# A change to a kernel

A Trainium2 kernel in raw Bass for eight cores. Each change is traced through the code before it is run; then its result is given, and at the end why.

## The inputs

From the reference program:

~~~python
D_MODEL = 1024
BATCH = 32
SEQ = 2048
DEPTH = 1
HEAD_DIM = 64
N_HEADS = D_MODEL // HEAD_DIM
NSA_HEADS = N_HEADS // 2
SB_HEADS = N_HEADS - NSA_HEADS
NSA_KV_GROUPS = 2
NSA_REP = NSA_HEADS // NSA_KV_GROUPS
CMP_BLOCK = 32
CMP_STRIDE = 16
CMP_HIDDEN = 256
SEL_BLOCK = 64
SEL_TOP = 8
SEL_QBLK = 32
WINDOW = 512
QBLK = 128
N_BUCKETS = 32
MAX_DISTANCE = 128
D_FF = 2816
CONV_WIDTH = 3
EPS = 1e-6
NEG_INF = -1e30
FORCED_BONUS = 1e6
NSA_WIDTH = NSA_HEADS * HEAD_DIM
SB_WIDTH = SB_HEADS * HEAD_DIM
KV_WIDTH = NSA_KV_GROUPS * HEAD_DIM
GATE_WIDTH = NSA_HEADS * 3
IN_SPLIT_SIZES = (NSA_WIDTH, KV_WIDTH, KV_WIDTH, KV_WIDTH, KV_WIDTH, KV_WIDTH, KV_WIDTH,
                  GATE_WIDTH, SB_WIDTH, SB_WIDTH, SB_WIDTH)
IN_COLS = sum(IN_SPLIT_SIZES)
def setup_inputs(seed: int = 0) -> dict:
    key = jax.random.key(seed)
    ks = jax.random.split(key, 24)
    f32 = jnp.float32
    L = DEPTH
    def normal(k, shape, scale):
        return jax.random.normal(k, shape, f32) * scale
    def gain(k, shape):
        return 1.0 + 0.02 * jax.random.normal(k, shape, f32)
    return {
        'x': normal(ks[0], (BATCH, SEQ, D_MODEL), 1.0),
        'norm1_w': gain(ks[1], (L, D_MODEL)),
        'w_in': normal(ks[2], (L, D_MODEL, IN_COLS), D_MODEL ** -0.5),
        'cmp_pos_k': normal(ks[3], (L, CMP_BLOCK, HEAD_DIM), 0.1),
        'cmp_pos_v': normal(ks[4], (L, CMP_BLOCK, HEAD_DIM), 0.1),
        'cmp_k_w1': normal(ks[5], (L, CMP_BLOCK * HEAD_DIM, CMP_HIDDEN), (CMP_BLOCK * HEAD_DIM) ** -0.5),
        'cmp_k_w2': normal(ks[6], (L, CMP_HIDDEN, HEAD_DIM), CMP_HIDDEN ** -0.5),
        'cmp_v_w1': normal(ks[7], (L, CMP_BLOCK * HEAD_DIM, CMP_HIDDEN), (CMP_BLOCK * HEAD_DIM) ** -0.5),
        'cmp_v_w2': normal(ks[8], (L, CMP_HIDDEN, HEAD_DIM), CMP_HIDDEN ** -0.5),
        'gate_b': normal(ks[9], (L, GATE_WIDTH), 0.01),
        'nsa_out_norm_w': gain(ks[10], (L, NSA_WIDTH)),
        'sb_out_norm_w': gain(ks[11], (L, SB_WIDTH)),
        'w_out': normal(ks[12], (L, D_MODEL, D_MODEL), D_MODEL ** -0.5),
        'norm2_w': gain(ks[13], (L, D_MODEL)),
        'w_up': normal(ks[14], (L, D_MODEL, 2 * D_FF), D_MODEL ** -0.5),
        'conv_w': normal(ks[15], (L, CONV_WIDTH, 2 * D_FF), CONV_WIDTH ** -0.5),
        'conv_b': normal(ks[16], (L, 2 * D_FF), 0.01),
        'w_down': normal(ks[17], (L, D_FF, D_MODEL), D_FF ** -0.5),
        'rel_bias': normal(ks[18], (N_BUCKETS, NSA_HEADS), 0.1),
        'final_norm_w': gain(ks[19], (D_MODEL,)),
    }
~~~

## The kernel

This version passes the check below. Parts that the changes do not touch are left out, as marked.

~~~python
import numpy as np
from contextlib import ExitStack
import concourse.bass as bass
import concourse.mybir as mybir
from concourse.bass_utils import run_bass_kernel_spmd
F32 = mybir.dt.float32
BF16 = mybir.dt.bfloat16
AF = mybir.ActivationFunctionType
ALU = mybir.AluOpType
AX = mybir.AxisListType
T = 2048
D = 1024
DFF = 2816
NCORE = 8
NEG = -30000.0
EPS = 1e-6
ENGS = ['pe', 'act', 'dve', 'pool', 'sp']
CH = 4096
NWS = 5
class Task:
    def __init__(self, eng, prio, grp, cost, r, w, ops):
        self.eng, self.prio, self.grp, self.cost, self.r, self.w, self.ops = eng, prio, grp, cost, r, w, ops
        self.nbytes = 0
def _hpush(h, x):
    h.append(x)
    i = len(h) - 1
    while i > 0:
        p = (i - 1) // 2
        if h[p] <= h[i]:
            break
        h[p], h[i] = h[i], h[p]
        i = p
# ... lines 33 to 130 left out
class Sched:
    def __init__(self):
        self.prog = {e: [] for e in ENGS}
        self.cnt = {e: 0 for e in ENGS}
        self.seen = {e: {} for e in ENGS}
        self.lastw = {}
        self.readers = {}
        self.dcnt = {}
        self.targets = {e: set() for e in ENGS}
        self.rec = None
        self.prio = 0.0
        self.grp = 0
    def _collect(self, r, w):
        deps = set()
        for k in r:
            deps.update(self.lastw.get(k, ()))
        for k in w:
            deps.update(self.lastw.get(k, ()))
            deps.update(self.readers.get(k, ()))
        return deps
# ... lines 151 to 165 left out
    def _record(self, opid, r, w):
        for k in r:
            self.readers.setdefault(k, set()).add(opid)
        for k in w:
            self.lastw[k] = {opid}
            self.readers[k] = set()
    def brk(self):
        self.grp += 1
    def fence(self, old, new):
        if self.rec is not None:
            self.rec.append(Task('fence', self.prio, self.grp, 0.0, set(), set(old) | set(new), [(tuple(old), tuple(new))]))
            return
        deps = self._collect((), list(old) + list(new))
        for k in new:
            self.lastw[k] = set(deps)
            self.readers[k] = set()
# ... lines 182 to 197 left out
    def dma(self, eng, out, in_, slot, r=(), w=(), nbytes=262144):
        if self.rec is not None:
            t = Task(eng, self.prio, self.grp, 0.55 if eng == 'pool' else 0.06, set(r), set(w), [(out, in_, slot, r, w)])
            t.nbytes = nbytes
            self.rec.append(t)
            self.brk()
            return
        waits = self._waits(eng, self._collect(r, w))
        n = self.dcnt.get(slot, 0) + 1
        self.dcnt[slot] = n
        src = ('dma', slot)
        self.prog[eng].append((waits, (lambda e, o=out, i=in_: e.dma_start(out=o, in_=i)), (src, n)))
        self._record((src, n), r, w)
    def flush(self):
# ... lines 212 to 236 left out
    def emit(self, nc, st):
        sems = {}
        def getsem(key):
            if key not in sems:
                sems[key] = st.enter_context(nc.semaphore("s%d" % len(sems)))
            return sems[key]
# ... lines 243 to 246 left out
        def wait_of(src, v):
            if isinstance(src, tuple):
                return getsem(src), 16 * v
            k = rank[src][v]
            return getsem((src, k // CH)), k % CH + 1
# ... lines 252 to 266 left out
        def run(name, e):
            for ws, fn, inc in plan[name]:
                for (s, v) in ws:
                    e.wait_ge(s, v)
                if fn is not None:
                    ins = fn(e)
                    if inc is not None:
                        ins.then_inc(inc[0], inc[1])
        block = st.enter_context(nc.Block())
        @block.tensor
        def _(e):
            run('pe', e)
        @block.scalar
        def _(e):
            run('act', e)
        @block.vector
        def _(e):
            run('dve', e)
        @block.gpsimd
        def _(e):
            run('pool', e)
        @block.sync
        def _(e):
            run('sp', e)
class Arena:
    def __init__(self, t, nelem_bf16):
        self.t = t
        self.n = nelem_bf16
        self.off = 0
        self.peak = 0
    def mark(self):
        return self.off
    def release(self, m):
        self.off = m
# ... lines 301 to 322 left out
def _t5_bucket_np(dist):
    n = np.maximum(dist, 0)
    nf = np.maximum(n, 1).astype(np.float32)
    lb = 16 + (np.log(nf / 16.0) / np.log(8.0) * 16.0).astype(np.int32)
    lb = np.minimum(lb, 31)
    return np.where(n < 16, n, lb)
def _win_chunks():
    ch = []
    for c in range(4):
        ch.append(list(range(128 * c, 128 * c + 128)))
    for g in range(2):
        ch.append(list(range(512 + 64 * g, 576 + 64 * g)) + list(range(640 + 64 * g, 704 + 64 * g)))
    ch.append(list(range(768, 896)))
    ch.append(list(range(1024, 1152)))
    for c in range(8):
        ch.append(list(range(1304 + 128 * c, 1304 + 128 * c + 128)))
    return ch
TA_COLS = list(range(896, 1024)) + list(range(1152, 1280)) + list(range(1280, 1304))
TB_COLS = list(range(2328, 2840))
# ... lines 342 to 406 left out
    cp = np.stack([cw[0], cw[1], cw[2], cb], axis=1).reshape(44, 128, 4).transpose(1, 0, 2)
# ... lines 408 to 410 left out
def build_program(nseq):
    nc = bass.Bass("TRN2", target_bir_lowering=False)
    S = Sched()
    dr = {}
    def din(name, shape):
        dr[name] = nc.dram_tensor(name, list(shape), F32, kind="ExternalInput").ap()
        return dr[name]
# ... lines 418 to 450 left out
    out_d = nc.dram_tensor("out", [nseq, T, D], F32, kind="ExternalOutput").ap()
    st = ExitStack()
    NEL = 106000
    arena_t = st.enter_context(nc.sbuf_tensor("arena", [128, NEL], BF16))
    A = Arena(arena_t, NEL)
    PSA = st.enter_context(nc.psum_tensor("ps", [128, 8, 512], F32))
    PS = [PSA[:, i, :] for i in range(8)]
    def psf(b):
        return PS[b]
    def psb(b):
        return PS[b].bitcast(BF16)
    def nel(ap):
        k = 1
        for q_ in ap.shape[1:]:
            k *= q_
        return k
    def mm(out, lhsT, rhs, start, stop, r, w, skip=False, half=False):
        c_ = max(0.07, 0.00043 * nel(out)) * (0.5 if half else 1.0)
        S.op('pe', lambda e, o=out, l=lhsT, rr=rhs, s0=start, s1=stop, sk=skip: e.matmul(o, lhsT=l, rhs=rr, start=s0, stop=s1, skip_group_check=sk), r=r, w=w, cost=c_)
    def tp(out, in_, idn, r, w):
        S.op('pe', lambda e, o=out, i=in_, d=idn: e.transpose(o, i, d), r=r, w=w, cost=0.12)
    def act(out, in_, func, r, w, bias=None, scale=None, accum=None, eng='act'):
        kw = {}
        if bias is not None:
            kw['bias'] = bias
        if scale is not None:
            kw['scale'] = scale
        if accum is not None:
            kw['accum_out'] = accum
        S.op('act', lambda e, o=out, i=in_, f=func, k=kw: e.activation(out=o, in_=i, func=f, **k), r=r, w=w, cost=0.18 + 0.00084 * nel(out) + (0.2 if accum is not None else 0.0))
    def vcost(eng, out, *ins):
        per = 0.0021 if eng == 'pool' else (0.00053 if all(q_.dtype == BF16 for q_ in (out,) + ins) else 0.00106)
        return 0.16 + per * nel(out)
    def tt(eng, out, in0, in1, op, r, w):
        S.op(eng, lambda e, o=out, a=in0, b=in1, p=op: e.tensor_tensor(out=o, in0=a, in1=b, op=p), r=r, w=w, cost=vcost(eng, out, in0, in1))
    def ts(eng, out, in0, s1, s2, op0, op1, r, w):
        if s2 is None:
            S.op(eng, lambda e, o=out, a=in0, s=s1, p=op0: e.tensor_single_scalar(out=o, in_=a, scalar=s, op=p), r=r, w=w, cost=vcost(eng, out, in0))
        else:
            S.op(eng, lambda e, o=out, a=in0, x1=s1, x2=s2, p0=op0, p1=op1: e.tensor_scalar(out=o, in0=a, scalar1=x1, scalar2=x2, op0=p0, op1=p1), r=r, w=w, cost=vcost(eng, out, in0))
    def stt(eng, out, in0, scalar, in1, op0, op1, r, w):
        S.op(eng, lambda e, o=out, a=in0, s=scalar, b=in1, p0=op0, p1=op1: e.scalar_tensor_tensor(out=o, in0=a, scalar=s, in1=b, op0=p0, op1=p1), r=r, w=w, cost=vcost(eng, out, in0))
    def cp(eng, out, in_, r, w):
        if eng == 'act':
            S.op('act', lambda e, o=out, i=in_: e.copy(out=o, in_=i), r=r, w=w, cost=0.18 + 0.00084 * nel(out))
        else:
            S.op(eng, lambda e, o=out, i=in_: e.tensor_copy(out=o, in_=i), r=r, w=w, cost=vcost(eng, out, in_))
    def rsq(vec, scale, key):
        act(vec, vec, AF.Ln, [key], [key], bias=EPS, scale=scale)
        act(vec, vec, AF.Exp, [key], [key], scale=-0.5)
    def run_pipeline(items, lags):
        n = len(items)
        L = max(lags)
        for s_ in range(n + L):
            for j_, lag in enumerate(lags):
                k = s_ - lag
                if 0 <= k < n:
                    items[k][j_]()
    def run_sched(items):
        ev = {}
        for k, stages in enumerate(items):
            for (lag, prio, fn) in stages:
                ev.setdefault(k + lag, []).append((prio, k, len(ev), fn))
        for s_ in sorted(ev):
            for e_ in sorted(ev[s_], key=lambda q: q[:2]):
                e_[3]()
    def memset(eng, ap, val, w):
        S.op(eng, lambda e, a=ap, v=val: e.memset(a, v), r=(), w=w, cost=0.1 + 0.0005 * nel(ap))
    def recip(v, key):
        S.op('dve', lambda e, v=v: e.reciprocal(out=v, in_=v), r=[key], w=[key], cost=0.17 + 0.0011 * nel(v))
    def reduce_add(out, in_, r, w):
        S.op('dve', lambda e, o=out, i=in_: e.tensor_reduce(out=o, in_=i, axis=AX.X, op=ALU.add), r=r, w=w, cost=0.16 + 0.00106 * nel(in_))
    ident = A.alloc([128], BF16)
# ... lines 524 to 527 left out
    strict = A.alloc([128], BF16)
    wincorr = A.alloc([128], BF16)
    band = A.alloc([224], BF16)
    patc = A.alloc([8, 512], BF16)
    addc = A.alloc([16, 32], F32)
    corr = A.alloc([8, 256], BF16)
    vcA = A.alloc([2, 97], BF16)
    b31c = A.alloc([8], F32)
# ... lines 536 to 538 left out
    onormw = A.alloc([512], F32)
    w2k = A.alloc([2, 128], BF16)
    w2v = A.alloc([2, 64], BF16)
    cbrow = A.alloc([256], F32)
# ... lines 543 to 545 left out
    S.rec = []
    S.prio = 1.0
    def ld(eng, dst, src, slot, wkey):
        S.dma(eng, dst, src, slot=slot, r=ld_after, w=wkey if isinstance(wkey, list) else [wkey], nbytes=512 * nel(dst))
    ld_after = []
    vck = [('vc', Q) for Q in range(4)]
    S.prio = -2.0
    ld('pool', ident, cid_d, 'c0', 'ident')
    ld('sp', normw1, n1_d[0:1, :].partition_broadcast(128), 'c10', 'normw1')
    S.prio = 1.0
# ... lines 556 to 558 left out
    def init_late():
        ld_after.append(('ub0', 1))
        S.prio = 1.0
        init_consts()
        S.prio = 0.0
    m0 = A.mark()
    corg = A.alloc([8, 256], F32)
    patg = A.alloc([8, 512], F32)
    cmk = A.alloc([256], F32)
    pmk = A.alloc([512], F32)
    posT = A.alloc([32], BF16)
    posB = A.alloc([32, 64], BF16)
    m0e = A.mark()
    A.release(m0)
    def init_consts():
        ld('sp', b31c, b31_d[0:1, :].partition_broadcast(128), 'c17', 'b31c')
        ld('pool', wincorr, cwc_d, 'c3', 'wincorr')
        ld('pool', band[0:42], cbd_d, 'c4', 'band')
        ld('sp', addc.rearrange("p a b -> p (a b)"), cadd_d, 'c5', 'addc')
        ld('pool', vcA[:, 0, 65:97], covl_d, 'c6', vck)
        ld('pool', vcA[:, 1, 65:97], covl_d, 'c7', vck)
        ld('sp', onormw, on_d[0:1, 0:512].partition_broadcast(128), 'c13', 'onormw')
        ld('pool', w2k.rearrange("p a b -> p (a b)"), w2k_d.rearrange("p a b -> p (a b)"), 'c14', 'w2k')
        ld('pool', w2v.rearrange("p a b -> p (a b)"), w2v_d.rearrange("p a b -> p (a b)"), 'c15', 'w2v')
        ld('pool', posT, posT_d, 'c16', 'posT')
        ld('sp', corg.rearrange("p a b -> p (a b)"), cor_d.rearrange("p a b -> p (a b)"), 'c18', 'corg')
        ld('sp', cmk, ccm_d, 'c23', 'cmk')
        ld('sp', patg[0:42].rearrange("p a b -> p (a b)"), pat_d.rearrange("p a b -> p (a b)"), 'c19', 'patg')
        ld('sp', pmk[0:42], cpm_d, 'c24', 'pmk')
        for h in range(8):
            stt('dve', corr[:, h, :], corg[:, h, :], b31c[:, h:h + 1], cmk, ALU.subtract, ALU.add, ['corg', 'b31c', 'cmk'], ['corr'])
        for h in range(8):
            stt('dve', patc[0:42, h, :], patg[0:42, h, :], b31c[0:42, h:h + 1], pmk[0:42], ALU.subtract, ALU.add, ['patg', 'b31c', 'pmk'], ['patc'])
        cp('dve', posB, posT.unsqueeze(2).to_broadcast([128, 32, 64]), ['posT'], ['posB'])
        S.prio = 2.0
        ld('pool', tri, ctri_d, 'c1', 'tri')
        ld('pool', trix, ctrx_d, 'c20', 'trix')
        ld('pool', strict, cstr_d, 'c2', 'strict')
        ld('sp', ones2, cone_d, 'c21', 'ones2')
        ld('sp', onormT, onT_d, 'c22', 'onormT')
        ld('sp', convp.rearrange("p a b -> p (a b)"), cp_d.rearrange("p a b -> p (a b)"), 'c9', 'convp')
    S.prio = -1.0
# ... lines 601 to 606 left out
    def w_load(src):
        k = wstate['issued']
        S.dma('pool', ws[k % NWS], src, slot='ws%d' % (k % NWS), w=[('ws', k % NWS)], nbytes=262144)
        wstate['issued'] = k + 1
    def w_issue():
        k = wstate['mlp']
        if k < len(mlp_plan):
            wstate['mlp'] = k + 1
            w_load(mlp_plan[k])
    def w_get():
        k = wstate['next']
        wstate['next'] = k + 1
        assert k < wstate['issued']
        return ws[k % NWS].rearrange("p (a b) -> p a b", a=8), ('ws', k % NWS)
    lo64, hi64 = slice(0, 64), slice(64, 128)
    groups = {}
    def buf(group, shape, dtype, keys):
        o0 = A.off
        ap = A.alloc(shape, dtype)
        groups.setdefault(group, []).append((o0, A.off, list(keys)))
        return ap
    live = [(m0, m0e, ['corg', 'patg', 'cmk', 'pmk', 'posT', 'posB'])]
    def claim(group):
        for (o0, o1, keys) in groups[group]:
# ... lines 631 to 647 left out
    qa = buf('att1', [8, 512], BF16, ['qa', ('qm', 0), ('qm', 1)])
    ksA = buf('att1', [2, 2048], BF16, ['ksM'] + [('ks', Q) for Q in R4])
    kwA = buf('att1', [2, 2, 512], BF16, [('kw', 0), ('kw', 1)])
    kcvcT = buf('att1', [16, 33, 2], BF16, ['kcvc', 'kch'])
    kcmpT = buf('att1', [2, 128], BF16, [('kc', Q) for Q in R4])
# ... lines 653 to 657 left out
    PT = [buf('n', [2, 512], BF16, [('PT', k)]) for k in range(4)]
# ... lines 659 to 682 left out
    geluT = buf('c', [2, 128], BF16, ['geluT'])
# ... lines 684 to 733 left out
    def fbank(ring):
        pos['f'] += 1
        return ring[pos['f'] % len(ring)]
    def evac(eng, dst, src, scale, rk, wk):
        if eng == 'act':
            act(dst, src, AF.Copy, rk, wk, scale=scale)
        else:
            ts('dve', dst, src, scale, None, ALU.mult, None, rk, wk)
    def chain(bk, n, l_fn, r_fn, rk):
        for dc in range(8):
            if dc == 4:
                S.brk()
                S.prio += 1.0
            mm(psf(bk)[:, 0:n], l_fn(dc), r_fn(dc), dc == 0, dc == 7, rk, [('ps', bk)])
        S.brk()
    def proj_F(Q, ch, ring, engs, parts):
        def go():
            w_load(win_d[ch].rearrange("p a b -> p (a b)"))
            wch, wk = w_get()
            bk = fbank(ring)
            chain(bk, 512, lambda dc: wch[:, dc, :], lambda dc: uT[:, dc, :], [wk, 'uT'])
            eng = engs[pos['f'] % len(engs)]
            for (dst, src, scale, keyw) in parts:
                evac(eng, dst, src(psf(bk)), scale, [('ps', bk)], [keyw])
        return go
    def norm1_units(b, Q, ring):
        units = []
        for il in range(4):
            def mk(il=il):
                i = 4 * Q + il
                xb, kx = xb4[il % 2], ('xb4', il % 2)
                ub, ku = ub3[il % 2], ('ub', il % 2)
                if Q == 0:
                    xb, kx = xb0[il % 3], ('xb0', il % 3)
                    ub, ku = ub0[il % 2], ('ub0', il % 2)
                kr = ('rstd', i)
                rc = rstd[:, i:i + 1]
                def go():
                    S.dma('sp', xb, x_d[b, 128 * i:128 * i + 128, :], slot='y%d' % (il % 3 if Q == 0 else 4 + il % 2), w=[kx], nbytes=524288)
                    if Q <= 1:
                        act(ub, xb, AF.Square, [kx], [ku, kr], accum=rc)
                    else:
                        tt('dve', xsq, xb, xb, ALU.mult, [kx], ['xsq'])
                        reduce_add(rc, xsq, ['xsq'], [kr])
                    rsq(rc, 1.0 / D, kr)
                    stt('dve', ub, xb, rc, normw1, ALU.mult, ALU.mult, [kx, kr, 'normw1'], [ku])
                    bk = fbank(ring)
                    S.brk()
                    for dc in range(8):
                        tp(psb(bk)[:, dc * 128:(dc + 1) * 128], ub[:, dc * 128:(dc + 1) * 128], ident, [ku, 'ident'], [('ps', bk)])
                    S.brk()
                    cp('dve', uT[:, :, 128 * il:128 * il + 128], psb(bk).rearrange("p (a b) -> p a b", a=8), [('ps', bk)], ['uT'])
                return go
            units.append(mk())
        return units
    def projn_units(Q, ring, engs):
        units = []
        for c in range(4):
            units.append(proj_F(Q, c, ring, engs, [(qa[0:64, 2 * c + e, :], (lambda p, e=e: p[64 * e:64 * e + 64, :]), 0.125, 'qa') for e in range(2)]))
        for g in range(2):
            units.append(proj_F(Q, 4 + g, ring, engs, [(kcvcT[:, :, 1:33, g].rearrange("p j n -> p n j"), (lambda p: p.rearrange("p (n j) -> p n j", j=16)), 1.0, 'kcvc')]))
        units.append(proj_F(Q, 6, ring, engs, [(ksA[0:64, g, 512 * Q:512 * Q + 512], (lambda p, g=g: p[64 * g:64 * g + 64, :]), 1.0, ('ks', Q)) for g in range(2)]))
        units.append(proj_F(Q, 7, ring, engs, [(kwA[0:64, g, Q % 2, :], (lambda p, g=g: p[64 * g:64 * g + 64, :]), 1.0, ('kw', Q % 2)) for g in range(2)]))
        for il in range(4):
            def mk(il=il):
                i = 4 * Q + il
                def go():
                    bk = fbank(ring)
                    chain(bk, 280, lambda dc: uT[:, dc, 128 * il:128 * il + 128], lambda dc: wta[:, dc, :], ['wta', 'uT'])
                    cp('dve', vAll[:, i, :, :, 0:64], psf(bk)[:, 0:256].rearrange("p (v g d) -> p v g d", v=2, g=2), [('ps', bk)], [('va', Q)])
                    tt('dve', gT[:, i, :], psf(bk)[:, 256:280], gateb, ALU.add, [('ps', bk), 'gateb'], [('gT', Q)])
                    if il == 3:
                        gv = gT[:, 4 * Q:4 * Q + 4, :]
                        act(gv, gv, AF.Exp, [('gT', Q)], [('gT', Q)], scale=-1.0)
                        ts('dve', gv, gv, 1.0, None, ALU.add, None, [('gT', Q)], [('gT', Q)])
                        recip(gv, ('gT', Q))
                return go
            units.append(mk())
        return units
    def comp_units(Q, ring):
        w1_, w1k = (w1s0, 'w1s0') if Q == 0 else (w1sb, 'w1sb')
        def c0():
            S.dma('pool', w1_.rearrange("p a b -> p (a b)"), w1_d.rearrange("p a b -> p (a b)"), slot=w1k, w=[w1k], nbytes=2097152)
        def c1():
            bk = fbank(ring)
            for i in range(32):
# ... lines 820 to 822 left out
                for kv in range(2):
                    rows = slice(64 * kv, 64 * kv + 64)
                    mm(psf(bk)[rows, 0:256], kcvcT[rows, i % 16, i // 16:i // 16 + 32, :].rearrange("p n g -> p (n g)"), w1_[rows, i, :], i == 0, i == 31, [w1k, 'kcvc', 'kch'], [('ps', bk)], skip=True, half=True)
            S.brk()
            if Q < 3:
                cp('dve', kcvcT[:, :, 0, :], kcvcT[:, :, 32, :], ['kcvc'], ['kch'])
            tt('dve', gx, psf(bk)[:, 0:256], cbrow, ALU.add, [('ps', bk), 'cbrow'], ['gx'])
            tt('dve', gt_, gx, gx, ALU.mult, ['gx'], ['gt'])
# ... lines 831 to 833 left out
            ts('dve', gt_, gt_, 1.0, None, ALU.add, None, ['gt'], ['gt'])
            recip(gt_, 'gt')
            tt('dve', gel, gx, gt_, ALU.mult, ['gx', 'gt'], ['gel'])
        def c2():
            bk = fbank(ring)
            for hcc in range(2):
                tp(psb(bk)[:, 128 * hcc:128 * hcc + 128], gel[:, 128 * hcc:128 * hcc + 128], ident, ['gel', 'ident'], [('ps', bk)])
            S.brk()
            cp('dve', geluT.rearrange("p a b -> p (a b)"), psb(bk)[:, 0:256], [('ps', bk)], ['geluT'])
        def c3():
            bk = fbank(ring)
            for hcc in range(2):
                mm(psf(bk)[0:64, 0:64], w2k[:, hcc, 0:64], geluT[:, hcc, 0:64], hcc == 0, hcc == 1, ['w2k', 'geluT'], [('ps', bk)], skip=True)
            S.brk()
            cp('dve', kcmpT[0:64, :, 32 * Q:32 * Q + 32], psf(bk)[0:64, 0:64].rearrange("p (n g) -> p g n", g=2), [('ps', bk)], [('kc', Q)])
            if Q == 0:
                memset('dve', kcmpT[0:64, :, 0:1], 0.0, [('kc', 0)])
        def c4():
            bk = fbank(ring)
            for g in range(2):
                for hcc in range(2):
                    mm(psf(bk)[0:32, 64 * g:64 * g + 64], geluT[:, hcc, 64 + g:128:2], w2v[:, hcc, :], hcc == 0 and g == 0, hcc == 1, ['w2v', 'geluT'], [('ps', bk)], skip=True)
            S.brk()
            cp('dve', vcA[32 * Q:32 * Q + 32, :, 0:64], psf(bk)[0:32, 0:128].rearrange("p (g d) -> p g d", g=2), [('ps', bk)], [('vc', Q)])
            if Q == 0:
                memset('dve', vcA[0:1, :, 0:64], 0.0, [('vc', 0)])
        return [c0, c1, c2, c3, c4]
    def projs_units(Q, ring, engs):
        def w0():
            S.dma('pool', wtb.rearrange("p a b -> p (a b)"), wtb_d.rearrange("p a b -> p (a b)"), slot='wtb', w=['wtb'], nbytes=1048576)
        units = [w0]
        for il in range(4):
            def mk(il=il):
                i = 4 * Q + il
                def go():
                    bk = fbank(ring)
                    chain(bk, 512, lambda dc: uT[:, dc, 128 * il:128 * il + 128], lambda dc: wtb[:, dc, :], ['wtb', 'uT'])
                    cp(engs[pos['f'] % len(engs)], vS[:, i, :], psf(bk), [('ps', bk)], [('vs', Q)])
                return go
            units.append(mk())
        return units
    def projqk_units(Q, hps, ring, engs):
        units = []
        for c in hps:
            units.append(proj_F(Q, 8 + c, ring, engs, [(qsT[:, c, :], (lambda p: p), 0.125, ('qs', c))]))
            units.append(proj_F(Q, 12 + c, ring, engs, [(ksbT[:, c, 512 * Q:512 * Q + 512], (lambda p: p), 1.0, ('kb', Q, c))]))
        return units
    st_ = {'f': 0}
    def zslot():
        pos['z'] += 1
        return 2 * (pos['z'] % 2)
    OB = 4
    okeys = [('ps', 4), ('ps', 5)]
    def finalize(g, rp, branch, Q):
        on, kon = onsa2[g], ('onsa', g)
# ... lines 889 to 891 left out
        OO = PSA[:, OB:OB + 2, :].rearrange("p e (a c) -> p e a c", a=4)
        h0 = 4 * g + 2 * rp
        ts('dve', rd, OO[:, :, :, 64], 1e-30, None, ALU.max, None, okeys, [('rd', f)])
        recip(rd, ('rd', f))
        gv = gT.rearrange("p a (h b) -> p b h a", b=3)[:, branch, h0:h0 + 2, 4 * Q:4 * Q + 4]
        tt('dve', sc, rd, gv, ALU.mult, [('rd', f), ('gT', Q)], [('sc', f)])
        ov = on.rearrange("p (a r) d -> p r a d", a=4)[:, 2 * rp:2 * rp + 2, :, :]
        scb = sc.unsqueeze(3).to_broadcast([128, 2, 4, 64])
        if branch == 0:
            tt('dve', impS[g][:, 2 * rp:2 * rp + 2, :, :], OO[:, :, :, 65:97], rd.unsqueeze(3).to_broadcast([128, 2, 4, 32]), ALU.mult, okeys + [('rd', f)], [('imp', g)])
        if branch == 2:
            tt('dve', ov, OO[:, :, :, 0:64], scb, ALU.mult, okeys + [('sc', f)], [kon])
        else:
            tt('dve', tm, OO[:, :, :, 0:64], scb, ALU.mult, okeys + [('sc', f)], [('tm', f)])
            tt('dve', ov, ov, tm, ALU.add, [('tm', f), kon], [kon])
    def topk(g, Q, ring):
# ... lines 908 to 910 left out
        for tl in range(4):
            S.op('dve', lambda e, tl=tl, sc_=sc_: e.max(out=top8[:, tl, :], in_=sc_[:, tl, :]), r=[ksc], w=['top8'], cost=0.2)
        ts('dve', thr, top8[:, :, 7], -5e29, None, ALU.max, None, ['top8'], ['thr'])
        tt('dve', negm[g], sc_, thr.unsqueeze(2).to_broadcast([128, 4, 32]), ALU.is_lt, [ksc, 'thr'], [('negm', g)])
        bk = fbank(ring)
        S.brk()
        for tl in range(4):
            tp(psb(bk)[0:32, tl * 128:tl * 128 + 128], negm[g][:, tl, :], ident, [('negm', g), 'ident'], [('ps', bk)])
        S.brk()
        cp('dve', qa[64:96, 4 * g:4 * g + 4, :], psb(bk)[0:32, 0:512].unsqueeze(1).to_broadcast([32, 4, 512]), [('ps', bk)], [('qm', g)])
    def headnorm(g, Q, ring):
        on, kon = onsa2[g], ('onsa', g)
# ... lines 923 to 926 left out
        tt('dve', nmb[g], sqt.rearrange("p (a r) d -> p a (r d)", a=4),
           onormw[:, 256 * g:256 * g + 256].unsqueeze(1).to_broadcast([128, 4, 256]), ALU.mult, ['sqt', 'onormw'], [('nm', g)])
        bk = fbank(ring)
        S.brk()
        for cc in range(2):
            for tl in range(4):
                tp(psb(bk)[:, 512 * cc + 128 * tl:512 * cc + 128 * tl + 128], nmb[g][:, tl, 128 * cc:128 * cc + 128], ident, [('nm', g), 'ident'], [('ps', bk)])
        S.brk()
        cp('act', mixT[:, 2 * g:2 * g + 2, 512 * Q:512 * Q + 512], psb(bk).rearrange("p (a b) -> p a b", a=2), [('ps', bk)], [('mix', Q)])
    def at(p0, lag):
        S.brk()
        S.prio = p0 + lag
    def cmp_item(Q, g, rp, k_, ring):
        def go(p0):
            zb = zslot()
            zk = [('ps', zb), ('ps', zb + 1)]
            pt, pk = PT[k_ % 4], ('PT', k_ % 4)
            nv = 32 * Q + 32
            hh = [4 * g + 2 * rp, 4 * g + 2 * rp + 1]
            kck = [('kc', q_) for q_ in range(Q + 1)]
            at(p0, 0)
            for e in range(2):
                mm(psf(zb + e)[0:nv, :], kcmpT[0:64, g, 0:nv], qa[0:64, hh[e], :], True, False, kck + ['qa'], [zk[e]])
            for e in range(2):
                mm(psf(zb + e)[0:nv, :], band[0:42, 96 - 32 * Q:96 - 32 * Q + nv], patc[0:42, hh[e], :], False, True, ['band', 'patc'], [zk[e]])
            act(pt[0:nv], PSA[0:nv, zb:zb + 2, :], AF.Exp, zk, [pk])
            at(p0, 2)
            for e in range(2):
                O = psf(OB + e).rearrange("p (a c) -> p a c", a=4)
                for tl in range(4):
                    mm(O[:, tl, 0:97], pt[0:nv, e, 128 * tl:128 * tl + 128], vcA[0:nv, g, :], tl == 0, tl == 3, [pk] + [('vc', q_) for q_ in range(Q + 1)], [okeys[e]], skip=True)
            at(p0, 2)
            finalize(g, rp, 0, Q)
            if rp == 1:
                at(p0, 4)
                topk(g, Q, ring)
        return go
    def att_item(Q, g, rp, branch, segs, first, last, k_, ring):
        def go(p0):
            zb = zslot()
            zk = [('ps', zb), ('ps', zb + 1)]
            pt, pk = PT[k_ % 4], ('PT', k_ % 4)
            hh = [4 * g + 2 * rp, 4 * g + 2 * rp + 1]
            lo = 128 * min(sg[1] for sg in segs)
            hi = 128 * (max(sg[2] for sg in segs) + 1)
            at(p0, 0)
            for e in range(2):
                ops = []
                for (c, t0, t1) in segs:
                    if branch == 1:
                        kT, kk = ksA[0:96, g, 128 * c:128 * c + 128], [('ks', c // 4), 'ksM']
                    else:
                        kT, kk = kwA[0:96, g, c // 4 % 2, 128 * (c % 4):128 * (c % 4) + 128], [('kw', c // 4 % 2)]
                    ops.append((kT, qa[0:96, hh[e], 128 * t0:128 * t1 + 128], 128 * t0, 128 * t1 + 128, kk + ['qa', ('qm', g)]))
                for (c, t0, t1) in segs:
                    a0, a1 = max(t0, c - 4 * Q), min(t1, c + 1 - 4 * Q)
                    if a0 <= a1:
                        o0 = a0 + 4 * Q - c
                        ops.append((ident, corr[:, hh[e], 128 * o0:128 * o0 + 128 * (a1 - a0 + 1)], 128 * a0, 128 * a1 + 128, ['ident', 'corr']))
                    if branch == 2 and t0 <= c + 4 - 4 * Q <= t1:
                        tw = c + 4 - 4 * Q
                        ops.append((ident, wincorr, 128 * tw, 128 * tw + 128, ['ident', 'wincorr']))
                for n_, (l_, r_, c0, c1, kk) in enumerate(ops):
                    mm(psf(zb + e)[:, c0:c1], l_, r_, n_ == 0, n_ == len(ops) - 1, kk, [zk[e]], skip=True)
            act(pt[:, :, lo:hi], PSA[:, zb:zb + 2, lo:hi], AF.Exp, zk, [pk])
            at(p0, 2)
            st0 = first
            for e in range(2):
                O = psf(OB + e).rearrange("p (a c) -> p a c", a=4)
                st1 = st0
                for (c, t0, t1) in segs:
                    for tl in range(t0, t1 + 1):
                        mm(O[:, tl, 0:65], pt[:, e, 128 * tl:128 * tl + 128], vAll[:, c, 0 if branch == 1 else 1, g, :], st1, False, [pk, ('va', c // 4)], [okeys[e]], skip=True)
                        st1 = False
            if last:
                at(p0, 2)
                finalize(g, rp, branch, Q)
                if branch == 1 and rp == 1:
                    at(p0, 6)
                    headnorm(g, Q, ring)
        return go
    def win_segs(Q):
        if Q == 0:
            return [[(0, 0, 3)], [(1, 1, 3)], [(2, 2, 3)], [(3, 3, 3)]]
        return [[(4 * Q - 4, 0, 0), (4 * Q + 1, 1, 3)], [(4 * Q - 3, 0, 1), (4 * Q + 2, 2, 3)], [(4 * Q - 2, 0, 2), (4 * Q + 3, 3, 3)],
                [(4 * Q - 1, 0, 3)], [(4 * Q, 0, 3)]]
    def nsa_items(Q, ring):
        items = []
        for branch, gs in ((2, (0,)), (0, (0,)), (2, (1,)), (0, (1,)), (1, (0, 1))):
            for g in gs:
                for rp in range(2):
                    if branch == 0:
                        items.append(cmp_item(Q, g, rp, len(items), ring))
                        continue
                    sl = win_segs(Q) if branch == 2 else [[(c, max(0, c - 4 * Q), 3)] for c in range(4 * Q + 4)]
                    for n_, segs in enumerate(sl):
                        items.append(att_item(Q, g, rp, branch, segs, n_ == 0, n_ == len(sl) - 1, len(items), ring))
        return items
    def sb_item(Q, hp, c, k_, ring):
        def go(p0):
            lo = 128 * (max(c, 4 * Q) - 4 * Q)
            zb = 0
            E, SP, X = Eb[k_ % 3], SPb[k_ % 3], Xb[k_ % 3]
            kE, kS, kX = ('E', k_ % 3), ('SP', k_ % 3), ('X', k_ % 3)
            diag = c >= 4 * Q
            first = (c == 4 * Q + 3)
            zk = [('ps', zb), ('ps', zb + 1)]
            ck = [('ps', 4), ('ps', 5)]
            hs = [lo64, hi64]
            at(p0, 0)
            for e in range(2):
                mm(psf(zb + e)[:, lo:512], ksbT[hs[e], hp, 128 * c:128 * c + 128], qsT[hs[e], hp, lo:512], True, not diag, [('kb', c // 4, hp), ('qs', hp)], [zk[e]], half=True)
            if diag:
                for e in range(2):
                    mm(psf(zb + e)[:, lo:lo + 128], ident, strict, False, True, ['ident', 'strict'], [zk[e]])
            act(E[:, :, lo:512], PSA[:, zb:zb + 2, lo:512], AF.Exp, zk, [kE])
            act(SP[:, :, lo:512], E[:, :, lo:512], AF.Ln, [kE], [kS], bias=1.0)
            at(p0, 1)
            for e in range(2):
                mm(psf(4 + e)[:, lo:512], tri, SP[:, e, lo:512], first, c == 0, ['tri', kS], [ck[e]], skip=True)
            act(X[:, :, lo:512], PSA[:, 4:6, lo:512], AF.Exp, ck, [kX], scale=-1.0)
            tt('dve', X[:, :, lo:512], E[:, :, lo:512], X[:, :, lo:512], ALU.mult, [kE, kX], [kX])
            at(p0, 1.5)
            if c > 0:
                for e in range(2):
                    mm(psf(4 + e)[:, lo:512], trix, SP[:, e, lo:512], False, False, ['trix', kS], [ck[e]], skip=True)
            at(p0, 2)
            for e in range(2):
                mm(psf(6)[hs[e], lo:512], vS[:, c, 128 * hp + 64 * e:128 * hp + 64 * e + 64], X[:, e, lo:512], first, c == 0, [kX, ('vs', c // 4)], [('ps', 6)], skip=True, half=True)
            if c == 0:
                ob, ko = osb[hp % 2], ('osb', hp % 2)
                cp('dve', ob, psf(6), [('ps', 6)], [ko])
                tt('dve', rsd, ob, ob, ALU.mult, [ko], ['rsd'])
                at(p0, 4)
                nb = fbank(ring)
                mm(psf(nb), ones2, rsd, True, True, ['ones2', 'rsd'], [('ps', nb)])
                at(p0, 4)
                act(rsd, psf(nb), AF.Ln, [('ps', nb), 'rsd'], ['rsd'], bias=EPS, scale=1.0 / 64)
                act(rsd, rsd, AF.Exp, ['rsd'], ['rsd'], scale=-0.5)
                stt('dve', mixT[:, 4 + hp, 512 * Q:512 * Q + 512], ob, onormT[:, 4 + hp:5 + hp], rsd, ALU.mult, ALU.mult, [ko, 'onormT', 'rsd'], [('mix', Q)])
        return go
    def sb_items(Q, ring):
        items = []
        for hp in range(4):
            for c in range(4 * Q + 3, -1, -1):
                items.append(sb_item(Q, hp, c, len(items), ring))
        return items
# ... lines 1074 to 1076 left out
        for (units, f0, f1) in fills:
# ... lines 1078 to 1092 left out
    def out_units(b, i, ring, busy):
# ... lines 1094 to 1096 left out
        rc, kr = rstd[:, i:i + 1], ('rstd', i)
        def u_h(half):
            def go():
                if half == 0:
                    S.dma('sp', xb, x_d[b, 128 * i:128 * i + 128, :], slot='hx%d' % (i % 2), w=[kx], nbytes=524288)
                bk = fbank(ring)
                for c in range(8):
                    if c == 4:
                        S.brk()
                        S.prio += 1.0
                    mm(psf(bk), mixT[:, c, 128 * i:128 * i + 128], wout[:, c, 512 * half:512 * half + 512], c == 0, c == 7, [('mix', i // 4), 'wout'], [('ps', bk)])
                S.brk()
                sl = slice(512 * half, 512 * half + 512)
                tt('dve', h_[:, sl], psf(bk), xb[:, sl], ALU.add, [('ps', bk), kx], [kh])
            return go
        def u_n():
            S.dma('sp', out_d[b, 128 * i:128 * i + 128, :], h_, slot='hst%d' % (i % 3), r=[kh], w=[('outh', i)], nbytes=524288)
            if busy:
                tt('pool', xb, h_, h_, ALU.mult, [kh], [kx])
                reduce_add(rc, xb, [kx], [kr])
            else:
                act(ub, h_, AF.Square, [kh], [ku, kr], accum=rc)
            rsq(rc, 1.0 / D, kr)
            stt('dve', ub, h_, rc, normw2, ALU.mult, ALU.mult, [kh, kr, 'normw2'], [ku])
        def u_t():
            bk = fbank(ring)
            S.brk()
            for dc in range(8):
                tp(psb(bk)[:, dc * 128:(dc + 1) * 128], ub[:, dc * 128:(dc + 1) * 128], ident, [ku, 'ident'], [('ps', bk)])
            S.brk()
            cp('dve' if busy or i % 2 else 'act', u2T[:, :, 128 * i:128 * i + 128], psb(bk).rearrange("p (a b) -> p a b", a=8), [('ps', bk)], [('u2', i)])
        return [u_h(0), u_h(1), u_n, u_t]
    def out_seq(b, tiles, ring, busy):
        us = [out_units(b, i, ring, busy) for i in tiles]
        seq = []
        for k in range(len(us) + 1):
            if k < len(us):
                seq += us[k][:3]
            if k > 0:
                seq.append(us[k - 1][3])
        return seq
    def actT(j):
        return actL[:, j, :] if j < 16 else actH[:, j - 16, :]
    def up_items(b, blk):
        items = []
        for j in range(22):
            def go(p0, j=j):
                n_ = j % 2
                for which, accs, fc in ((0, accg, j), (1, accv_, 22 + j)):
                    wch, wk = w_get()
                    pb = 4 * n_ + 2 * which
                    gk = [('ps', pb), ('ps', pb + 1)]
                    for half in range(2):
                        at(p0, 0)
                        c0 = 1024 * blk + 512 * half
                        for dc in range(8):
                            mm(psf(pb + half), wch[:, dc, :], u2T[:, dc, c0:c0 + 512], dc == 0, dc == 7, [wk] + [('u2', i) for i in range(c0 // 128, c0 // 128 + 4)], [gk[half]])
                    G = PSA[:, pb:pb + 2, :].rearrange("p a b -> p (a b)")
                    ac, ak = accs[n_], ('acc', which, n_)
                    act(ac, G, AF.Identity, gk + ['convp'], [ak], bias=convp[:, fc, 3:4], scale=convp[:, fc, 2:3])
                    stt('dve', ac[:, 1:1024], G[:, 0:1023], convp[:, fc, 1:2], ac[:, 1:1024], ALU.mult, ALU.add, gk + ['convp', ak], [ak])
                    stt('dve', ac[:, 2:1024], G[:, 0:1022], convp[:, fc, 0:1], ac[:, 2:1024], ALU.mult, ALU.add, gk + ['convp', ak], [ak])
                    if blk == 0:
                        cp('dve', halo[:, fc, :], G[:, 1022:1024], gk + [ak], [('halo', fc)])
                    else:
                        stt('dve', ac[:, 0:2], halo[:, fc, :], convp[:, fc, 0:1], ac[:, 0:2], ALU.mult, ALU.add, [('halo', fc), 'convp', ak], [ak])
                        stt('dve', ac[:, 0:1], halo[:, fc, 1:2], convp[:, fc, 1:2], ac[:, 0:1], ALU.mult, ALU.add, [('halo', fc), 'convp', ak], [ak])
                    w_issue()
                act(accg[n_], accg[n_], AF.Silu, [('acc', 0, n_)], [('acc', 0, n_)])
                tt('pool', actT(j), accg[n_], accv_[n_], ALU.mult, [('acc', 0, n_), ('acc', 1, n_)], [('act', j)])
                if blk == 0:
                    S.dma('pool', wdn[:, j, :], wdn_d[j], slot='wdn%d' % (j % 4), r=[('act', max(0, j - 2))], w=[('wdn', j)], nbytes=262144)
            items.append(go)
        return items
    def down_items(b, blk):
        items = []
        for tl in range(8):
            i = 8 * blk + tl
            for half in range(2):
                def go(p0, tl=tl, i=i, half=half):
                    xb, kx = dxb[i % 2], ('dx', i % 2)
                    ob, ko = dob[i % 2], ('do', i % 2)
                    kf = ('fx', i)
                    if half == 0:
                        S.dma('sp', xb, out_d[b, 128 * i:128 * i + 128, :], slot='dx%d' % (i % 2), r=[('outh', i)], w=[kx], nbytes=524288)
                    pb = 4 + (2 * tl + half) % 4
                    at(p0, 0)
                    for j in range(22):
                        if j in (8, 16, 20):
                            S.brk()
                        mm(psf(pb), actT(j)[:, 128 * tl:128 * tl + 128], wdn[:, j, 512 * half:512 * half + 512], j == 0, j == 21, [('act', j), ('wdn', j)], [('ps', pb)])
                    S.brk()
                    sl = slice(512 * half, 512 * half + 512)
                    tt('dve', xb[:, sl], psf(pb), xb[:, sl], ALU.add, [('ps', pb), kx], [kx])
                    if half == 1:
                        act(ob, xb, AF.Square, [kx], [ko, kf], accum=fx[:, i:i + 1])
                        rsq(fx[:, i:i + 1], 1.0 / D, kf)
                        stt('dve', ob, xb, fx[:, i:i + 1], normwf, ALU.mult, ALU.mult, [kx, kf, 'normwf'], [ko])
                        S.dma('sp', out_d[b, 128 * i:128 * i + 128, :], ob, slot='ost%d' % (i % 2), r=[ko], w=[('outf', i), ('outh', i)], nbytes=524288)
                items.append(go)
        return items
    def prelude(b, ring):
        def p0():
            claim('att1')
            claim('x0')
            S.dma('pool', wta.rearrange("p a b -> p (a b)"), wta_d.rearrange("p a b -> p (a b)"), slot='wta', w=['wta'], nbytes=573440)
            for g in range(2):
                S.dma('pool', ksA[64:96, g, :], cblk_d, slot='blk%d' % g, w=['ksM'])
            memset('dve', kwA[64:96].rearrange("p a b c -> p (a b c)").bitcast(F32), 0.0, [('kw', 0), ('kw', 1)])
            memset('dve', qa[64:96].rearrange("p a b -> p (a b)").bitcast(F32), 0.0, [('qm', 0), ('qm', 1)])
            memset('dve', vAll[:, :, :, :, 64:65], 1.0, [('va', Q) for Q in range(4)])
            memset('dve', kcvcT[:, :, 0:1, :], 0.0, ['kch'])
        def p1():
            claim('w10')
            comp_units(0, ring)[0]()
        def p2():
            bk = fbank(ring)
            for i in range(32):
                for kv in range(2):
                    rows = slice(64 * kv, 64 * kv + 64)
                    mm(psf(bk)[rows, 0:256], posB[rows, i, :], w1s0[rows, i, :], i == 0, i == 31, ['w1s0', 'posB'], [('ps', bk)], skip=True, half=True)
            S.brk()
            cp('dve', cbrow, psf(bk)[:, 0:256], [('ps', bk)], ['cbrow'])
        return [p0] + norm1_units(b, 0, ring) + ([init_late] if b == 0 else []) + [p1] + projn_units(0, ring, ['act', 'dve']) + ([p2] if b == 0 else [])
    RP = [0, 1, 2, 3]
# ... lines 1222 to 1225 left out
    for b in range(nseq):
        S.prio = pos['p'] + 0.5
# ... lines 1228 to 1234 left out
        for Q in range(4):
            claim('n')
            claim('wtb')
            RN, RS = [6, 7], [2, 3, 7]
# ... lines 1239 to 1243 left out
            claim('s')
            units = projqk_units(Q, range(nh, 4), RS, ['dve'])
            if Q < 3:
                cu = comp_units(Q + 1, RS)
                def c_1(cu=cu):
                    claim('c')
                    cu[1]()
                units += [cu[0]] + norm1_units(b, Q + 1, RS) + projn_units(Q + 1, RS, ['act', 'dve'] if Q == 0 else ['dve']) + [c_1] + cu[2:]
            else:
                def o_0():
                    claim('u2')
                    claim('out')
                    S.dma('pool', wout, wout_d.rearrange("c p n -> p c n"), slot='wout', w=['wout'], nbytes=2097152)
                    S.dma('sp', normw2, n2_d[0:1, :].partition_broadcast(128), slot='nw2', w=['normw2'], nbytes=524288)
# ... lines 1258 to 1281 left out
_CACHE = {}
def kernel(**inputs):
    x = np.ascontiguousarray(np.asarray(inputs['x'], dtype=np.float32))
    B = x.shape[0]
# ... lines 1286 to 1299 left out
~~~

## The check

Each version is built for the chip and then run in the instruction-level simulator with its race detector on. The run must end, and the outputs must be finite and agree with the reference within bounds. A version can fail by a data race, a semaphore race, a deadlock, NaN or inf, wrong values, a read of memory that it has not written, or a refusal by the build. The simulator fills memory that was never written with NaN and refuses most reads of bytes that still belong to an earlier tile. The race detector takes semaphore waits and drains, with what follows from them, as order. Queue order serves between TensorE's matmuls and transposes, except in the row-tile case below; on another engine it does not order a compute instruction's write after an earlier compute instruction's read, whatever the distance. It also counts as data races, when nothing orders them, two engines on one PSUM bank and 32-partition quadrant, reads included; two matmuls from different row tiles of one tiling mode into one bank and quadrant; and two Pool instructions in which different Q7 cores both read or both write the same 16 partitions, the cores being counted from each operand's start partition. A wait on an engine's compute instruction covers its earlier compute instructions. Most reads of SBUF or PSUM bytes last written under another tensor's name are refused, padding included.

## Change 1, to the kernel above

~~~diff
--- before.py
+++ after.py
@@ -789,11 +789,11 @@
     def projn_units(Q, ring, engs):
         units = []
         for c in range(4):
-            units.append(proj_F(Q, c, ring, engs, [(qa[0:64, 2 * c + e, :], (lambda p, e=e: p[64 * e:64 * e + 64, :]), 0.125, 'qa') for e in range(2)]))
+            units.append(proj_F(Q, c, ring, engs, [(qa[0:64, 2 * c + e, :], (lambda p, e=e: p[64 * e:64 * e + 64, :]), 0.125, 'qa') for e in range(2)] + [(patc[64:128, c, :], (lambda p: p[64:128, :]), 0.125, 'q2')]))
         for g in range(2):
             units.append(proj_F(Q, 4 + g, ring, engs, [(kcvcT[:, :, 1:33, g].rearrange("p j n -> p n j"), (lambda p: p.rearrange("p (n j) -> p n j", j=16)), 1.0, 'kcvc')]))
         units.append(proj_F(Q, 6, ring, engs, [(ksA[0:64, g, 512 * Q:512 * Q + 512], (lambda p, g=g: p[64 * g:64 * g + 64, :]), 1.0, ('ks', Q)) for g in range(2)]))
-        units.append(proj_F(Q, 7, ring, engs, [(kwA[0:64, g, Q % 2, :], (lambda p, g=g: p[64 * g:64 * g + 64, :]), 1.0, ('kw', Q % 2)) for g in range(2)]))
+        units.append(proj_F(Q, 7, ring, engs, [(kwA[64 * e:64 * e + 64, g, Q % 2, :], (lambda p, g=g: p[64 * g:64 * g + 64, :]), 1.0, ('kw', Q % 2)) for e in range(2) for g in range(2)]))
         for il in range(4):
             def mk(il=il):
                 i = 4 * Q + il
@@ -843,11 +843,11 @@
         def c3():
             bk = fbank(ring)
             for hcc in range(2):
-                mm(psf(bk)[0:64, 0:64], w2k[:, hcc, 0:64], geluT[:, hcc, 0:64], hcc == 0, hcc == 1, ['w2k', 'geluT'], [('ps', bk)], skip=True)
+                mm(psf(bk)[:, 0:64], w2k[:, hcc, :], geluT[:, hcc, 0:64], hcc == 0, hcc == 1, ['w2k', 'geluT'], [('ps', bk)], skip=True)
             S.brk()
-            cp('dve', kcmpT[0:64, :, 32 * Q:32 * Q + 32], psf(bk)[0:64, 0:64].rearrange("p (n g) -> p g n", g=2), [('ps', bk)], [('kc', Q)])
+            cp('dve', kcmpT[:, :, 32 * Q:32 * Q + 32], psf(bk)[:, 0:64].rearrange("p (n g) -> p g n", g=2), [('ps', bk)], [('kc', Q)])
             if Q == 0:
-                memset('dve', kcmpT[0:64, :, 0:1], 0.0, [('kc', 0)])
+                memset('dve', kcmpT[:, :, 0:1], 0.0, [('kc', 0)])
         def c4():
             bk = fbank(ring)
             for g in range(2):
@@ -936,6 +936,9 @@
     def at(p0, lag):
         S.brk()
         S.prio = p0 + lag
+    qk = ['qa', 'q2']
+    def qe(e, h, c0, c1):
+        return qa[0:64, h, c0:c1] if e == 0 else patc[64:128, h // 2, c0:c1]
     def cmp_item(Q, g, rp, k_, ring):
         def go(p0):
             zb = zslot()
@@ -946,7 +949,7 @@
             kck = [('kc', q_) for q_ in range(Q + 1)]
             at(p0, 0)
             for e in range(2):
-                mm(psf(zb + e)[0:nv, :], kcmpT[0:64, g, 0:nv], qa[0:64, hh[e], :], True, False, kck + ['qa'], [zk[e]])
+                mm(psf(zb + e)[0:nv, :], kcmpT[64 * e:64 * e + 64, g, 0:nv], qe(e, hh[0], 0, 512), True, False, kck + [qk[e]], [zk[e]], half=True)
             for e in range(2):
                 mm(psf(zb + e)[0:nv, :], band[0:42, 96 - 32 * Q:96 - 32 * Q + nv], patc[0:42, hh[e], :], False, True, ['band', 'patc'], [zk[e]])
             act(pt[0:nv], PSA[0:nv, zb:zb + 2, :], AF.Exp, zk, [pk])
@@ -970,24 +973,25 @@
             lo = 128 * min(sg[1] for sg in segs)
             hi = 128 * (max(sg[2] for sg in segs) + 1)
             at(p0, 0)
+            ops = []
+            for (c, t0, t1) in segs:
+                for e in range(2):
+                    if branch == 1:
+                        ops.append((e, ksA[0:96, g, 128 * c:128 * c + 128], qa[0:96, hh[e], 128 * t0:128 * t1 + 128], 128 * t0, 128 * t1 + 128, [('ks', c // 4), 'ksM', 'qa', ('qm', g)], False))
+                    else:
+                        ops.append((e, kwA[64 * e:64 * e + 64, g, c // 4 % 2, 128 * (c % 4):128 * (c % 4) + 128], qe(e, hh[0], 128 * t0, 128 * t1 + 128), 128 * t0, 128 * t1 + 128, [('kw', c // 4 % 2), qk[e]], True))
             for e in range(2):
-                ops = []
-                for (c, t0, t1) in segs:
-                    if branch == 1:
-                        kT, kk = ksA[0:96, g, 128 * c:128 * c + 128], [('ks', c // 4), 'ksM']
-                    else:
-                        kT, kk = kwA[0:96, g, c // 4 % 2, 128 * (c % 4):128 * (c % 4) + 128], [('kw', c // 4 % 2)]
-                    ops.append((kT, qa[0:96, hh[e], 128 * t0:128 * t1 + 128], 128 * t0, 128 * t1 + 128, kk + ['qa', ('qm', g)]))
                 for (c, t0, t1) in segs:
                     a0, a1 = max(t0, c - 4 * Q), min(t1, c + 1 - 4 * Q)
                     if a0 <= a1:
                         o0 = a0 + 4 * Q - c
-                        ops.append((ident, corr[:, hh[e], 128 * o0:128 * o0 + 128 * (a1 - a0 + 1)], 128 * a0, 128 * a1 + 128, ['ident', 'corr']))
+                        ops.append((e, ident, corr[:, hh[e], 128 * o0:128 * o0 + 128 * (a1 - a0 + 1)], 128 * a0, 128 * a1 + 128, ['ident', 'corr'], False))
                     if branch == 2 and t0 <= c + 4 - 4 * Q <= t1:
                         tw = c + 4 - 4 * Q
-                        ops.append((ident, wincorr, 128 * tw, 128 * tw + 128, ['ident', 'wincorr']))
-                for n_, (l_, r_, c0, c1, kk) in enumerate(ops):
-                    mm(psf(zb + e)[:, c0:c1], l_, r_, n_ == 0, n_ == len(ops) - 1, kk, [zk[e]], skip=True)
+                        ops.append((e, ident, wincorr, 128 * tw, 128 * tw + 128, ['ident', 'wincorr'], False))
+            of = [[n_ for n_, o_ in enumerate(ops) if o_[0] == e] for e in range(2)]
+            for n_, (e, l_, r_, c0, c1, kk, hf) in enumerate(ops):
+                mm(psf(zb + e)[:, c0:c1], l_, r_, n_ == of[e][0], n_ == of[e][-1], kk, [zk[e]], skip=True, half=hf)
             act(pt[:, :, lo:hi], PSA[:, zb:zb + 2, lo:hi], AF.Exp, zk, [pk])
             at(p0, 2)
             st0 = first
@@ -1202,7 +1206,6 @@
             S.dma('pool', wta.rearrange("p a b -> p (a b)"), wta_d.rearrange("p a b -> p (a b)"), slot='wta', w=['wta'], nbytes=573440)
             for g in range(2):
                 S.dma('pool', ksA[64:96, g, :], cblk_d, slot='blk%d' % g, w=['ksM'])
-            memset('dve', kwA[64:96].rearrange("p a b c -> p (a b c)").bitcast(F32), 0.0, [('kw', 0), ('kw', 1)])
             memset('dve', qa[64:96].rearrange("p a b -> p (a b)").bitcast(F32), 0.0, [('qm', 0), ('qm', 1)])
             memset('dve', vAll[:, :, :, :, 64:65], 1.0, [('va', Q) for Q in range(4)])
             memset('dve', kcvcT[:, :, 0:1, :], 0.0, ['kch'])
~~~

### Trace

1. The diff in order.
 - `projn_units`, chunks 0 to 3: a third evacuation writes `patc[64:128, c, :]`, key `'q2'`, from PSUM rows 64:128.
 - Chunk 7: four evacuations instead of two fill `kwA` rows 0:64 and 64:128.
 - `c3`: the matmul uses all 128 columns of `w2k`, and the copy and memset cover all 128 partitions of `kcmpT`.
 - New `qk` and `qe` choose `qa[0:64]` or `patc[64:128]`.
 - `cmp_item`: score matmul e uses rows 64e..64e+63 and still writes bank zb+e.
 - `att_item`: the op list now alternates e; branch 2 uses 64 rows at 64e; start and stop come from `of`.
 - `prelude`: the memset of `kwA[64:96]` goes.

2. Does `patc[64:128, c]` hold the head that `qe` expects? Chunk c carries heads 2c and 2c+1, rows 64:128 being head 2c+1. `qe(1, hh[0], ...)` takes h // 2 with hh[0] = 4g+2rp: for g=0, rp=0 slot 0 is head 1; for g=0, rp=1 slot 1 is head 3; for g=1, rp=1 slot 3 is head 7. These are hh[1] each time, and the 0.125 scale is the same. The shape [8,512] has slots 0..3. The values agree.

3. Do those bytes collide with the constants in `patc`? The init `stt` writes `patc[0:42, h, :]` and the bias matmul reads `patc[0:42, hh[e], :]`. Rows 64:128 are disjoint from both. `patc` is allocated before `m0`, so it shares no bytes with claimed groups. Reads carry `qk[1]`, that is `'q2'`, so the rewrite for Q+1 collects the readers of Q. Nothing is left open there.

4. `kwA` without its memset: who writes rows 64:128 before the first read? For Q=0, chunk 7 loops e over 0,1 and g over 0,1 and fills `kwA[64*e:64*e+64, g, 0, :]` under `('kw', 0)`. Window reads at Q=0 have c in 0..3, so c // 4 % 2 = 0. At Q=1 parity 1 is filled first, and segments use c = 0..7, both parities. At Q=3 the parities are those of Q=2 and Q=3. Every row read is written, under the key that the read names. The dropped `('qm', g)` dependency goes with rows 64:96 of `qa`, which branch 2 no longer reads.

5. `c3`: the output is [128, 64] fp32, 256 bytes in one bank, and the stationary operand is 128 columns. `w2k` is loaded whole by `'c14'`. Whether columns 64:128 repeat 0:64 is decided in `_prep_weights`, which is left out. The copy writes all partitions of the columns 32Q..32Q+31, and the read `kcmpT[64:128, g, 0:nv]` has nv = 32Q+32, covered by the keys `('kc', 0..Q)`.

6. `att_item` flags. Take Q=1, first window item: segs (0,0,0) and (5,1,3). Ops are e0 seg 0, e1 seg 0, e0 seg 5, e1 seg 5, then the e0 bias ops and the e1 bias ops. `of[0][0]` = 0 and `of[1][0]` = 1, so each bank gets a single start on its first matmul, and later columns find clear bits and overwrite. The last op of each e stops. In branch 1 the alternation only changes order. The accumulation is right.

7. Row tiles in `att_item`. In branch 2, e=0 scores sit on rows 0:64 into bank zb, and e=1 scores on rows 64:128 into bank zb+1. Bank zb+1 then receives `ident` matmuls with 128 rows. That is another tiling mode, not another row tile of one mode. All 64-row matmuls into one bank use one row tile. Between items that reuse the bank stands the `act` read, which the next writer collects. No conflict arises here.

8. Row tiles in `cmp_item`. The four matmuls are:
 - `kcmpT[0:64]` into bank zb, rows 0:64;
 - `kcmpT[64:128]` into bank zb+1, rows 64:128;
 - `band[0:42, ...]` with `patc[0:42, hh[0]]` into bank zb, rows 0:42;
 - `band[0:42, ...]` with `patc[0:42, hh[1]]` into bank zb+1, rows 0:42.

 A contraction of 42 rows needs more than one 32-row strip and fits the 64-row tile at row 0. The second and fourth matmuls therefore both have 64-row tiles, one at row 64 and one at row 0, with the same output partitions 0:nv (32 at Q=0, 128 at Q=3) and the same 512 columns of bank zb+1.

 Before the change both sat on row tile 0, where queue order is enough. Now they are different row tiles of one mode in one bank and quadrant. The Trainium skill's PSUM page says that such tiles may not access one bank at the same time and that software must synchronise them; it reports a collision error or silently wrong sums.

9. Does anything order these two? The fourth lists `zk[1]` as written, so `_collect` returns the second matmul as a dependency. Whether `_waits` turns a dependency of PE on PE into a semaphore wait is left out. The printed waits on `band` and `patc` concern the DMA and the DVE, whose work does not depend on the second matmul. The third matmul, in bank zb between them, is only in queue order. Nothing printed drains TensorE between them.

10. Do other 64-row pairs show the same clash? In `c1` and `p2` row tile kv writes `psf(bk)[rows, ...]`, so different quadrants. In `sb_item` the two row tiles write banks 0 and 1, and the `strict` matmul there has 128 rows. The compressed branch is the only place with a 64-row tile at 64 and a 42-row matmul at 0 in one bank.

11. Weighing. Values, first writes, keys and flags hold on the printed lines, subject to the unseen contents of `w2k`. The compressed item puts two row tiles of the 64-row mode into bank zb+1, in every compressed item from g=0, rp=0 at Q=0 on. Only an unseen PE-on-PE wait in `_waits` could order them. The forecast is a data race reported at the `band` matmul with e=1.

Verdict before the run: it fails with a data race (chance of passing: 17 in 100).

### Result

The version failed with a data race.

~~~text
PsumBankConflict: PSUM bank conflict (core 0): PE WRITE(ps) and the earlier PE WRITE(ps) both use PSUM bank 3, partitions 0-31, and nothing orders them: the earlier instruction is PE instruction #352 and engine PE is only synchronized with PE instructions through #328. PSUM collision: two Tensor Engine matmuls from different row tiles (stationary operands at SBUF partitions 64 and 0, tiling mode 64x32) write the same PSUM bank quadrant (partitions 0-31 and 0-31) without ordering. The PE array runs different row tiles of one tiling mode concurrently; on trn2 this is NRT error 1004 (PSUM_COLLISION) at 4 or more fp32 columns per matmul and silently wrong sums at 1-2 columns.
Prior Instruction I-440 :  PE Matmult out=[dt.float32@ps_set+1536:[[4096, 32], [1, 512]]] in=[dt.bfloat16@arena_set+6785136:[[106000, 64], [1, 512]], dt.bfloat16@arena_set+6833810:[[106000, 64], [1, 32]]] start_tensor_calc=True stop_tensor_calc=False tile_size=(64, 32) tile_position=(64, 0) 
Current Instruction I-443 :  PE Matmult out=[dt.float32@ps_set+1536:[[4096, 32], [1, 512]]] in=[dt.bfloat16@arena_set+1648:[[106000, 42], [1, 512]], dt.bfloat16@arena_set+1008:[[106000, 42], [1, 32]]] start_tensor_calc=False stop_tensor_calc=True tile_size=(64, 32) tile_position=(0, 0)  update:S[s2]++1
~~~

## Trying a fix

Step 8 found this fault: instruction I-440 is the e=1 score matmul on partition 64, I-443 the e=1 `band` matmul on partition 0, both in bank 3, partitions 0-31, mode 64x32. PE is synchronized only through #328, before #352. The e=1 bias operands must move to partition 64.

~~~diff
--- before.py
+++ after.py
@@ -590,4 +590,6 @@
         for h in range(8):
             stt('dve', patc[0:42, h, :], patg[0:42, h, :], b31c[0:42, h:h + 1], pmk[0:42], ALU.subtract, ALU.add, ['patg', 'b31c', 'pmk'], ['patc'])
+        cp('dve', band[64:106], band[0:42], ['band'], ['band'])
+        cp('dve', patc[64:106, 4:8, :], patc[0:42, 1:8:2, :], ['patc'], ['patc'])
         cp('dve', posB, posT.unsqueeze(2).to_broadcast([128, 32, 64]), ['posT'], ['posB'])
         S.prio = 2.0
@@ -952,5 +954,5 @@
                 mm(psf(zb + e)[0:nv, :], kcmpT[64 * e:64 * e + 64, g, 0:nv], qe(e, hh[0], 0, 512), True, False, kck + [qk[e]], [zk[e]], half=True)
             for e in range(2):
-                mm(psf(zb + e)[0:nv, :], band[0:42, 96 - 32 * Q:96 - 32 * Q + nv], patc[0:42, hh[e], :], False, True, ['band', 'patc'], [zk[e]])
+                mm(psf(zb + e)[0:nv, :], band[64 * e:64 * e + 42, 96 - 32 * Q:96 - 32 * Q + nv], patc[64 * e:64 * e + 42, hh[e] if e == 0 else 4 + hh[e] // 2, :], False, True, ['band', 'patc'], [zk[e]])
             act(pt[0:nv], PSA[0:nv, zb:zb + 2, :], AF.Exp, zk, [pk])
             at(p0, 2)
~~~

Both e=1 matmuls now use the row tile at 64, so queue order serves in bank zb+1. The copied odd heads 1, 3, 5, 7 land in slots 4 to 7 of `patc[64:106]`, clear of the queries in slots 0 to 3; no space or DMA slot is added. The copies carry the keys that the matmuls read. The main risk is wrong values: `w2k` columns 64:128 must repeat 0:64, which no printed line shows. A pass is likely. Chance of passing: 83 in 100.

The patched version passed the check.

The pass confirms that both matmuls into bank zb+1 may run in queue order once they share the row tile at 64, and that the copied operands give accepted values; the patched version was not run on a chip. The forecast's doubt about `w2k` columns 64:128 did not come true. The patch cures the fault, keeps the whole change, and adds two DVE copies at set-up. The move to partition 64 was a choice and not the only cure: a semaphore wait between the two matmuls would also order them. The printed code shows no other place to mend.

## Why change 1 failed

The Trainium skill's PSUM page gives the deciding rule: different row tiles of one tiling mode may not write one bank at the same time, and software must order them. The check counts this per bank and 32-partition quadrant, and both matmuls write partitions 0-31 of bank 3. In the passing kernel both matmuls had operands starting at partition 0, one row tile, where queue order is enough. The failing version can go wrong on a chip too, if the two writes overlap in time: the page reports measured collisions.

The trace in hindsight. The forecast was right, by the right cause. Step 8 decided it, and its count of 42 rows as a 64-row tile is borne out by the message. Step 9 left open whether `_waits`, which is left out, orders PE against PE; the message settles that nothing orders this pair. Step 5 left the contents of `w2k` columns 64:128 to `_prep_weights`; the patched version keeps those lines, so the check accepts the values. Step 7's view that 128-row `ident` matmuls belong to another mode fits the same pass.

To carry over. When a matmul in an accumulation moves to another row tile, check every other matmul that writes the same PSUM bank and 32-partition quadrant. One from a different row tile of the same tiling mode must not be left unordered there: moving it to the same row tile cures that, and so does a wait or an explicit drain between the two; a contraction of 42 rows counts as a 64-row tile.
